# A change to a kernel

A Trainium2 kernel in raw Bass. Each change is traced through the code before it is run; then its result is given, and at the end why.

## The inputs

From the reference program:

~~~python
D_MODEL = 1024
BATCH = 1
SEQ = 256
DEPTH = 2
CHUNK = 64
Q_BLOCK = 128
PLE_DIM = 256
MLA_HEADS = 4
MLA_NOPE = 64
MLA_ROPE = 32
MLA_V = 64
MLA_Q_RANK = 192
MLA_KV_RANK = 128
ROPE_THETA = 10000.0
DIFF_HEADS = 4
DIFF_QK = 64
DIFF_V = 2 * DIFF_QK
SB_HEADS = 4
SB_D = 64
REL_BUCKETS = 32
REL_MAX_DIST = 128
N_EXPERTS = 16
N_GROUPS = 4
EXPERTS_PER_GROUP = N_EXPERTS // N_GROUPS
TOP_K = 2
D_EXPERT = 512
MLA_IN = MLA_Q_RANK + MLA_KV_RANK + MLA_ROPE
DIFF_IN = 2 * DIFF_HEADS * 2 * DIFF_QK + DIFF_HEADS * DIFF_V
SB_IN = 3 * SB_HEADS * SB_D
D_IN = MLA_IN + DIFF_IN + SB_IN
D_MIX = MLA_HEADS * MLA_V + DIFF_HEADS * DIFF_V + SB_HEADS * SB_D
DEEPNORM_ALPHA = (2 * DEPTH) ** 0.25
DEEPNORM_BETA = (8 * DEPTH) ** -0.25
EPS = 1e-5
NEG_INF = -1e30
N_META = 16
GRID_W = 64
BLOCK = 128
FRONT_PAD = BLOCK - N_META
EPS_2 = 1e-6
D_FF = 4 * D_MODEL
A_HEADS = 4
A_DK = 128
A_DV = 128
A_CHUNK = 64
A_CONV = 5
A_QKW = A_HEADS * A_DK
A_VW = A_HEADS * A_DV
B_HEADS = 8
B_KV = 2
def setup_inputs(seed=0):
    out = dict(first_inputs(seed))
    for name, value in second_inputs(seed + 1).items():
        if name != "x":
            out[name + "_2"] = value
    return out
def setup_inputs(seed=0):
    import zlib
    import numpy as np
    out = dict(_drawn_inputs(seed))
    spreads = {}
    factors = {'mla_q_norm': 8.0,
     'mla_kv_norm': 4.355,
     'attn_norm_g_2': 3.746,
     'a_out_norm_g_2': 6.909,
     'b_q_norm_g_2': 8.0,
     'b_k_norm_g_2': 8.0,
     'b_sink_2': 8.0,
     'c_q_norm_g_2': 8.0,
     'c_k_norm_g_2': 8.0}
    for name, (base, spread) in spreads.items():
        noise = np.random.default_rng([zlib.crc32(name.encode()), seed]).standard_normal(out[name].shape)
        drawn = base * np.exp(spread * noise) if base else spread * noise
        out[name] = __import__('jax').numpy.asarray(drawn.astype(out[name].dtype))
    for name, factor in factors.items():
        out[name] = (out[name] * factor).astype(out[name].dtype)
    return out
~~~

## The kernel

This version passes the check below. Parts that the changes do not touch are left out, as marked.

~~~python
import concourse.bass as bass
from concourse import mybir
from contextlib import ExitStack
import numpy as np
import math
F32 = mybir.dt.float32
F32R = mybir.dt.float32r
I32 = mybir.dt.int32
ALU = mybir.AluOpType
ACT = mybir.ActivationFunctionType
AX = mybir.AxisListType
P = 128
DM = 1024
KC = DM // P
S = 256
NT = S // P
# ... lines 17 to 49 left out
N_META, GRID_W, LEVELS = 16, 64, 7
HB = P // 2
BLOCKS = (slice(0, HB), slice(HB, P))
NT2 = NT + 1
LT = S + N_META
EPS2 = 1e-6
D_FF = 4 * DM
A_H, A_D, A_CONV = 4, 128, 5
A_W = A_H * A_D
NA = 3 * A_H
B_H, B_KV, B_HD, B_WIN = 8, 2, 64, 128
B_QW, B_KVW = B_H * B_HD, B_KV * B_HD
# ... lines 62 to 65 left out
BA = 4 * A_H
KVB = BA + 2 * B_KVW
TOKP = NT2 * P
def rows(t):
    return P if t < NT else N_META
def cols(t):
    return slice(t * P, t * P + rows(t))
def const_tables():
    parts, at, n = [], {}, 0
# ... lines 75 to 79 left out
        at[name] = (n, a.shape[1])
# ... lines 81 to 97 left out
    for lev in range(LEVELS):
# ... lines 99 to 104 left out
    cut = n
# ... lines 106 to 112 left out
    meta = np.arange(N_META) - N_META
# ... lines 114 to 117 left out
    for name, fn in (("ax_cos", np.cos), ("ax_sin", np.sin)):
# ... lines 119 to 122 left out
CONST, CAT, CONST1, CONST2 = const_tables()
EDGE_BUCKETS = [b for b, _ in sorted(T5_EDGES, key=lambda x: x[1])]
NSLOT = 6
SLOT_W = 4096
def program(nc, A, out):
    ctx = ExitStack()
    with ctx:
# ... lines 130 to 133 left out
        def sb_pair(name, n):
            at = (nc.sbuf_base + 31) // 32 * 32
            return sb(name, n), nc.alloc_sbuf_tensor_at(name + "_r", [P, n], F32R, offset=at)
        ps = ctx.enter_context(nc.psum_tensor("ps", [P, 8, 512], F32))
        ring, ring_r = sb_pair("ring", NSLOT * SLOT_W)
# ... lines 139 to 142 left out
        ln_par = sb("ln_par", 2 * DM)
# ... lines 144 to 156 left out
        def C(name):
            a, n = CAT[name]
            if a < CONST1:
                return consts[:, a:a + n]
            return ln_par[:, a - CONST1:a - CONST1 + n] if a < CONST2 else bias_t[:, a - CONST2:a - CONST2 + n]
        ident = C("ident")
# ... lines 163 to 267 left out
        qkvF = view(3312, NA * TOKP, pat="p (c s) -> p c s", c=NA)
        tzT = view(7920, A_H * LT, pat="p (c s) -> p c s", c=A_H)
        tqb = view(9456, NT2 * B_QW, pat="p (t n) -> p t n", t=NT2)
        tkvb = view(10992, NT2 * KVB, pat="p (t n) -> p t n", t=NT2)
        cacc = view(11808, 8 * LT, pat="p (c s) -> p c s", c=8)
        ktok = view(0, NT2 * A_W, pat="p (t h d) -> p t h d", t=NT2, h=A_H)
        vtok = view(1536, NT2 * A_W, pat="p (t h d) -> p t h d", t=NT2, h=A_H)
        qp = y_t[:, 0:NT2 * B_QW].rearrange("p (t n) -> p t n", t=NT2)
        WORK2 = 2 * SLOT_W
        def work(a, n, **kw):
            v = ring[:, WORK2 + a:WORK2 + a + n]
            if kw:
                v = v.rearrange(kw.pop("pat"), **kw)
            return v
        def heads(v):
# ... lines 283 to 295 stand in the diff
        resid = [heads(work(11264 + d * 512, 512)) for d in range(2)]
        vnew = [heads(work(12288 + d * 512, 512)) for d in range(2)]
        kdec = [heads(work(13312 + d * 512, 512)) for d in range(2)]
        oacc = work(14336, NT2 * A_W, pat="p (t n) -> p t n", t=NT2)
        sq_w = work(3 * SLOT_W, NT2 * (B_QW + B_KVW), pat="p (h d) -> p h d", d=B_HD)
        wo32 = work(14336, 4 * LT, pat="p (k s) -> p k s", k=4)
        qpT = work(0, 4 * LT, pat="p (h s) -> p h s", h=4)
        kpT = work(1088, LT)
        w_prob = [work(a, 4 * LT, pat="p (h w) -> p h w", h=4) for a in (1408, 2496, 6656)]
        w_pT = [work(a, 3 * 512, pat="p (b h q) -> p b h q", b=3, h=4) for a in (3584, 5120)]
# ... lines 306 to 319 left out
        uT_lo = h_r[:, 0:KC * LT].rearrange("p (k s) -> p k s", s=LT)
# ... lines 321 to 329 left out
        yw_hi, yd_hi = (view(a, 4 * LT, of=arena_r, pat="p (k s) -> p k s", k=4) for a in (9456, 0))
# ... lines 331 to 352 left out
        gcl, egc, edec, egl = tiny2(48), tiny2(24), tiny2(24), tiny2(24)
# ... lines 354 to 372 left out
        uT_ev = sem("uT_ev")
        pad_zero = sem("pad_zero")
        ab_mm, ab_ev = sem("ab_mm"), sem("ab_ev")
        conv_done, conv_act, sq_ready = sem("conv_done"), sem("conv_act"), sem("sq_ready")
        l2_mm, l2_log, l2_inv, l2_done = sem("l2_mm"), sem("l2_log"), sem("l2_inv"), sem("l2_done")
        s_taken = sem("s_taken")
        tok_mm, tok_ev = sem("tok_mm"), sem("tok_ev")
        qn_ready, qT2_mm, qT2_ev = sem("qn_ready"), sem("qT2_mm"), sem("qT2_ev")
        decay_dve, decay_act, gc_mm = (sem(n) for n in ("decay_dve", "decay_act", "gc_mm"))
        kk_mm, row_in, row_mm, dec_arg, dec_exp, u_init, t_mm, t_ev = (sem(n) for n in (
            "kk_mm", "row_in", "row_mm", "dec_arg", "dec_exp", "u_init", "t_mm", "t_ev"))
        bt_ready, x_mm, x_ev, vw_mm, ut_ready = (sem(n) for n in ("bt_ready", "x_mm", "x_ev", "vw_mm", "ut_ready"))
# ... lines 385 to 389 left out
        uT_full, uT_hi_ev, sq_hi, sq_full = (sem(n) for n in ("uT_full", "uT_hi_ev", "sq_hi", "sq_full"))
# ... lines 391 to 416 left out
        s_mm, s_ready, s_exp = sem("s_mm"), sem("s_ready"), sem("s_exp")
# ... lines 418 to 440 left out
        AB_GROUPS = [(s, j, None, P) for s in range(3) for j in range(4)] \
            + [(s, None, t, n) for s, n in ((5, KVB), (3, B_QW)) for t in range(NT2)] \
            + [(4, j, None, P) for j in range(A_H)]
        NAB = len(AB_GROUPS)
        NAB_FIRST = NAB - 2
# ... lines 446 to 448 left out
        SPLIT = LT // 2
        AB_LAST = [max(i for i, g in enumerate(AB_GROUPS) if g[0] == s) + 1 for s in range(6)]
        C_GROUPS = [(0, t, C_QW) for t in range(NT2)] + [(4 + half, t, 512 * half) for t in range(NT) for half in range(2)]
# ... lines 452 to 463 stand in the diff
        S_BASE = [4 * DEPTH, 4 * DEPTH + 2 * len(ATT[0])]
        P_BASE = [NT * DEPTH, NT * DEPTH + len(ATT[0])]
        base2 = [slot_count(n, DEPTH) for n in range(NSLOT)]
# ... lines 467 to 531 left out
        def _(sp):
# ... lines 533 to 593 left out
            ab_cols = [0, A_W, 2 * A_W, 4 * A_W + BA, 3 * A_W]
            for i, c0 in enumerate(ab_cols):
                wait_last_experts(DEPTH - 1, i)
                sp.dma_start(slot(i, KC), cols_of("w_in_ab", c0, 512)).then_inc(slot_full[i], 16)
            wait_last_experts(DEPTH - 1, 5)
# ... lines 599 to 606 stand in the diff
                if n % 2 == 0:
                    src = A["w_ff1"][L].rearrange("(k p) n -> p k n", p=P)[:, :, bass.ds(j * 512, 512)]
# ... lines 609 to 652 left out
        def _(pool):
# ... lines 654 to 657 left out
        def _(pe):
            def mm(o, lhsT, rhs, a, z):
                return pe.matmul(o, lhsT, rhs, start=a, stop=z)
# ... lines 661 to 681 left out
            for l in range(DEPTH):
# ... lines 683 to 943 left out
                def turn(R, r, i, more):
                    def both(bank, x, n, j, chunks):
# ... lines 946 to 1005 left out
            def project_out(L):
                n = FF_N[L]
                for u in range(8):
                    q = OUT_Q[L][u % 4]
                    if u < 4:
                        pe.wait_ge(uT_ev, OUT_X[L][u])
# ... lines 1012 to 1035 left out
            def residual_in():
                for g in OUT_ORDER:
                    half, tk = g % 2, g // 2
                    pe.wait_ge(res_ev, KC * DEPTH)
                    if 4 + g == MS_BANK[3]:
# ... lines 1041 to 1047 stand in the diff
                    if which == 0:
                        r, (a, b, c) = tile_rows(t), SCORE_BANK
                        if i > 0:
                            pe.wait_ge(s_taken, GRP * (i - 1) + 3)
                        mm(ps[0:r, a, 0:LT], q(t, g, 0), k(g), True, True)
                        if i == 0:
                            pe.wait_ge(dec_arg, 2 * NT2 - 1)
# ... lines 1055 to 1061 left out
                    for hd in range(GRP):
                        if i > 0:
                            pe.wait_ge(s_taken, GRP * (base - ATT_BASE[0] + i - 1) + hd + 1)
                        ins = mm(ps[0:tile_rows(t), hd, 0:LT], q(t, g, hd), k(g), True, True)
                    ins.then_inc(s_mm, 1)
                def turn(i):
                    t, _ = steps[i]
# ... lines 1069 to 1071 left out
                    pe.wait_ge(p_ready, P_BASE[which] + i + 1)
# ... lines 1073 to 1091 left out
                if later_queries:
                    later_queries()
                if gates:
                    gates(0)
                for i in range(len(steps) + 2):
                    if i + 1 < len(steps):
# ... lines 1098 to 1103 stand in the diff
                        turn(i - 1)
                    if i > 1:
                        weigh(i - 2)
# ... lines 1107 to 1111 left out
            def decay_sums():
                pe.wait_ge(decay_dve, 2)
# ... lines 1114 to 1117 left out
            def decay_rows(n):
# ... lines 1119 to 1122 left out
                def gates(t, d):
# ... lines 1124 to 1127 left out
                row(0, *gates(t0, d0)).then_inc(row_mm, 1)
                if n > 0:
                    pe.wait_ge(dec_arg, 2 * n)
                row(1, beta3[:, t0, d0 * 4:d0 * 4 + 4], ident)
                row(2, beta3[:, t1, d1 * 4:d1 * 4 + 4], ident).then_inc(row_in, 1)
                pe.wait_ge(dec_exp, 2 * n + 1)
                row(0, *gates(t1, d1)).then_inc(row_mm, 1)
# ... lines 1135 to 1141 left out
            for i, (s, j, t, n) in enumerate(AB_GROUPS[:NAB_FIRST]):
# ... lines 1143 to 1155 left out
                ins.then_inc(ab_mm, 1)
# ... lines 1157 to 1163 left out
            pe.wait_ge(ab_ev, NAB_FIRST)
# ... lines 1165 to 1176 left out
            def gate_half(n):
                i, j = NAB_FIRST + n // 2, A_H - 2 + n // 2
                if n == 0:
                    pe.wait_ge(dec_arg, 2 * NT2)
                elif n == 2:
                    pe.wait_ge(ab_ev, i)
                w = ring[:, 4 * SLOT_W:5 * SLOT_W].rearrange("p (k n) -> p k n", k=KC)
                for k in range(KC // 2 * (n % 2), KC // 2 * (n % 2) + KC // 2):
# ... lines 1185 to 1215 stand in the diff
                            for r in BLOCKS:
                                ins = mm(ps[r, xb, c], BTC[u][r, hd, :], T_[u][r, hd, :], True, True)
                        else:
# ... lines 1219 to 1226 stand in the diff
                            for r in BLOCKS:
                                ins = mm(ps[r, xb, c], XC[u][r, hd, :], UC[u][r, hd, :], True, True)
# ... lines 1229 to 1265 stand in the diff
                pe.wait_ge(st_ready, i - 1)
                for hd in range(A_H):
                    mm(ps[:, d, hd * P:(hd + 1) * P], qkvF[:, A_H + hd, tc], state[d][:, hd, :], True, True)
                for hd in range(A_H):
                    ins = mm(ps[:, 2 + d, hd * P:(hd + 1) * P], qkvF[:, hd, tc], state[d][:, hd, :], True, True)
# ... lines 1271 to 1302 left out
            def feed_forward(L):
# ... lines 1304 to 1348 left out
                def step(j, d, first=False, last=False):
# ... lines 1350 to 1390 left out
            def later_queries():
# ... lines 1392 to 1401 left out
        def _(act):
            chain = [0]
            def link(ins):
                ins.then_inc(act_chain, 1)
                chain[0] += 1
                act.wait_ge(act_chain, chain[0])
            def copy(o, i, scale=1.0):
                return act.activation(o, i, ACT.Copy, scale=scale)
# ... lines 1410 to 1419 left out
            def load_ln(n):
                l, which = n // 2, n % 2 + 1
# ... lines 1422 to 1444 left out
            for l in range(DEPTH):
# ... lines 1446 to 1462 left out
                def sides(first, end):
                    a, _ = CAT["t5_step"]
# ... lines 1465 to 1670 left out
            def attend(which, probs, pTs, tile_rows, between=None):
                steps, base = ATT[which], ATT_BASE[which]
                def exps(i):
                    t, g = steps[i]
                    r = tile_rows(t)
                    act.wait_ge(s_ready, base + i + 1)
                    if which == 0:
                        act.activation(sk2[0:r, 4 * i:4 * i + 4], sk2[0:r, 4 * i:4 * i + 4], ACT.Exp)
                    for hd in range(GRP):
                        c = 4 * i + hd
                        ins = act.activation(probs[i % 3][0:r, hd, :], probs[i % 3][0:r, hd, :], ACT.Exp,
                                             bias=nm2[0:r, c:c + 1], accum_out=sm2[0:r, c:c + 1])
                    ins.then_inc(s_exp, 1)
                def outputs(i):
                    t, g = steps[i]
                    n = GRP if which else GRP // 2
                    c = n * g
                    act.wait_ge(o_mm, base + i + 1)
                    copy((wo32, uT)[which][:, c:c + n, cols(t)], ps[:, 7, 0:n * tile_rows(t)].rearrange("p (c s) -> p c s", c=n)).then_inc(o_ev, 1)
                    if which == 1:
                        act.wait_ge(o_ev, base + i + 1)
                        copy(yc_hi[:, c:c + n, cols(t)], uT[:, c:c + n, cols(t)]).then_inc(uT_hi_ev, 1)
                exps(0)
                for i, (t, g) in enumerate(steps):
                    r = tile_rows(t)
                    if i + 1 < len(steps):
                        exps(i + 1)
                    if which == 0 and i in (2, 4):
                        n = NAB_FIRST + i // 2 - 1
                        act.wait_ge(ab_mm, n + 1)
                        copy(tzT[:, A_H - 2 + i // 2 - 1, :], ps[:, Z_BANK, 0:LT]).then_inc(ab_ev, 1)
                    act.wait_ge(pT_mm, base + i + 1)
                    for b in range(NT2):
                        ins = copy(pTs[i % 2][0:rows(b), b, :, 0:r], heads(ps[0:rows(b), 4 + b, :])[:, :, 0:r])
                    ins.then_inc(pT_ev, 1)
                    if between:
                        between(i)
                    if i > 0:
                        outputs(i - 1)
                outputs(len(steps) - 1)
            def out_high(L, u):
                if u % 4 == 0:
                    act.wait_ge(slot_full[OUT_SLOT[L][u // 4]], OUT_FULL[L][u // 4])
                act.wait_ge(unit_used, OUT_UNITS[L] + u + 1)
                copy(OUT_HI[L][u], out_unit(ring, L, u)).then_inc(hi_ready, 1)
# ... lines 1716 to 1745 left out
            for i, (s, j, t, n) in enumerate(AB_GROUPS[:NAB_FIRST]):
# ... lines 1747 to 1759 left out
                ins.then_inc(ab_ev, 1)
                c = i - 2
                if 0 <= c < NA:
                    act.wait_ge(conv_done, c + 1)
                    act.activation(qkvF[:, c, 0:S], cacc[:, c % 8, N_META:LT], ACT.Silu)
                    act.activation(qkvF[:, c, S:LT], cacc[:, c % 8, 0:N_META], ACT.Silu).then_inc(conv_act, 1)
# ... lines 1766 to 1768 left out
                for n in range(c, c + 1) if c < 4 else range(2 * c - 4, 2 * c - 2):
                    if n >= 0:
                        act.activation(cacc[:, n, :], qkvF[:, n, 0:LT], ACT.Square).then_inc(sq_ready, 1)
# ... lines 1772 to 1781 left out
            for t in range(NT2):
                copy(qpT[:, :, cols(t)], heads(ps[:, 4 + t, :])[:, :, 0:rows(t)]).then_inc(qT2_ev, 1)
            copy(kpT, ps[:, 7, 0:LT]).then_inc(qT2_ev, 1)
            act.wait_ge(l2_log, 2 * A_H)
# ... lines 1786 to 1824 stand in the diff
                n = FF_N[L]
                def high_part(U, n, d, q, j):
# ... lines 1827 to 1830 left out
                    copy(ff_hi[n % HI_BUFS], ff_unit(ring, d, q)).then_inc(hi_ready, 1)
# ... lines 1832 to 1839 left out
                if L == 0:
                    for t in range(NT2):
                        act.wait_ge(yT_ev, 4 * DEPTH + t + 1)
                        copy(yd_hi[:, :, cols(t)], uT[:, 0:A_H, cols(t)]).then_inc(uT_hi_ev, 1)
# ... lines 1844 to 1853 left out
                for c in range(KC):
                    act.wait_ge(uT_full, KC * (2 * L + 1) + c + 1)
                    copy(uT_hi[:, c, 0:n], uT[:, c, 0:n]).then_inc(uT_hi_ev, 1)
# ... lines 1857 to 1861 left out
                def step(j, d, first=False, last=False):
# ... lines 1863 to 1894 left out
        def _(dve):
            chain = [0]
            def link(ins):
                ins.then_inc(dve_chain, 1)
                chain[0] += 1
                dve.wait_ge(dve_chain, chain[0])
            def tt(o, a, b, op):
                return dve.tensor_tensor(o, a, b, op)
# ... lines 1903 to 1955 left out
            for l in range(DEPTH):
# ... lines 1957 to 2210 left out
                def select(col, r):
                    a, _ = CAT["iota"]
# ... lines 2213 to 2282 left out
            def attend(which, probs, tile_rows, between=None):
                steps, base = ATT[which], ATT_BASE[which]
# ... lines 2285 to 2392 left out
            dve.tensor_copy(tB[:, 0:1], g_t[:, 0:1]).then_inc(decay_dve, 1)
            dve.wait_ge(gc_mm, 1)
            link(dve.tensor_copy(gcl, ps[:, 3, 0:48]))
            tt(edec, gcl[:, 24:48], gcl[:, 0:24], ALU.subtract).then_inc(decay_dve, 1)
            def decays(n):
                for i, (t, d) in enumerate(DEC_PAIRS[n]):
# ... lines 2399 to 2401 left out
                    tt(DECB[t][d], DEC[t][d], heads(ps[:, 1 + i, :]), ALU.mult).then_inc(dec_arg, 1)
            decays(0)
            dve.wait_ge(ab_ev, 4 * 3 + 2 * NT2)
            link(ts(gqs[:, 0:B_HD], p_bq, B_HD ** -0.5, None, ALU.mult))
            w_q, w_k = [], []
            for t in range(NT2):
# ... lines 2408 to 2411 left out
                x = tkvb[:, t, BA:BA + B_KVW].rearrange("p (h d) -> p h d", d=B_HD)
# ... lines 2413 to 2415 left out
            decays(1)
            decays(2)
            def delta_inputs(i):
# ... lines 2419 to 2495 stand in the diff
            def first_residual(i):
                s, d, t = SCAN[i]
                tt(resid[d], vtok[:, t, :, :], per_head(beta_t, i), ALU.mult).then_inc(r_ready, 1)
            def next_residual(i):
                s, d, t = SCAN[i]
                dve.wait_ge(ks_mm, i - 1)
                link(tt(resid[d], heads(ps[:, d, :]), per_head(egc, i), ALU.mult))
# ... lines 2503 to 2518 left out
            def step_out(i):
# ... lines 2520 to 2522 left out
                if s == 0:
                    dve.tensor_copy(state[d], heads(ps[:, d, :])).then_inc(st_ready, 1)
                    link(dve.tensor_copy(O, heads(ps[:, 6 + d, :])))
                    return
                if s == 1:
                    tt(state[d], state[d], heads(ps[:, d, :]), ALU.add).then_inc(st_ready, 1)
                link(tt(O, O, heads(ps[:, 6 + d, :]), ALU.add))
            first_residual(0)
            first_residual(1)
# ... lines 2532 to 2537 stand in the diff
            decayed_keys(2)
            next_residual(3)
# ... lines 2540 to 2545 stand in the diff
            next_residual(5)
            from_state(4, False)
# ... lines 2548 to 2553 left out
            def low_of_delta(t):
                dve.wait_ge(uT_hi_ev, 1 + t + 1)
                tt(uT_lo[:, 0:A_H, cols(t)], uT[:, 0:A_H, cols(t)], yd_hi[:, :, cols(t)].bitcast(F32), ALU.subtract).then_inc(uT_ev, 1)
            for t in range(NT2):
                dve.wait_ge(yT_mm, t + 1)
                tt(uT[:, 0:A_H, cols(t)], ps[:, 2 * t, 0:A_H * rows(t)].rearrange("p (c s) -> p c s", c=A_H), tzT[:, :, cols(t)], ALU.mult).then_inc(yT_ev, 1)
# ... lines 2560 to 2562 left out
            def feed_forward(L):
# ... lines 2564 to 2568 left out
                def low_part(U, n, d, q):
                    dve.wait_ge(hi_ready, U + 1)
                    tt(ff_unit(ring_r, d, q), ff_unit(ring, d, q), ff_hi[n % HI_BUFS].bitcast(F32), ALU.subtract).then_inc(lo_ready, 1)
                def squares_of_relu(j, d):
# ... lines 2573 to 2576 left out
                    tt(fh_lo[d][:, :, 0:FF_N[L]], fh[d][:, :, 0:FF_N[L]], fh_hi[d][:, :, 0:FF_N[L]].bitcast(F32), ALU.subtract).then_inc(f1_ev, 4)
# ... lines 2578 to 2609 left out
                def step(j, d, first=False, last=False):
# ... lines 2611 to 2703 left out
~~~

## The check

Each version is built for the chip and then run in the instruction-level simulator with its race detector on. The run must end, and the outputs must be finite and agree with the reference within bounds. A version can fail by a data race, a semaphore race, a deadlock, NaN or inf, wrong values, a read of memory that it has not written, or a refusal by the build. The simulator fills memory that was never written with NaN and refuses most reads of bytes that still belong to an earlier tile.

## Change 1, to the kernel above

~~~diff
--- before.py
+++ after.py
@@ -283,13 +283,15 @@
             return v.rearrange("p (h d) -> p h d", h=4)
         U_ = [[heads(work((2 * t + d) * 512, 512)) for d in range(2)] for t in range(NT2)]
         QKT = [[heads(work(3072 + (2 * t + d) * 512, 512)) for d in range(2)] for t in range(NT2)]
-        X_ = [heads(work(7168 + u * 2048, 512)) for u in range(4)]
-        BT = [heads(work(7680 + u * 2048, 512)) for u in range(4)]
-        at_space = [work(6144 + u * 2048, 512) for u in range(4)] + [ring[:, 6144 + d * 512:6144 + (d + 1) * 512] for d in range(2)]
-        t_space = [work(6656 + u * 2048, 512) for u in range(4)] + [ring[:, 7168 + d * 512:7168 + (d + 1) * 512] for d in range(2)]
-        ATD, ATO = ([heads(v[:, a:a + 256]) for v in at_space] for a in (0, 256))
-        T_, UC = ([heads(v[:, a:a + 256]) for v in t_space] for a in (0, 256))
-        XC, BTC = ([heads(work(a + u * 2048, 256)) for u in (0, 1, 2, 3, 2, 3)] for a in (7168, 7680))
+        X_ = [heads(work(7168, 512))]
+        BT = [heads(work(7680 + u * 2048, 512)) for u in range(2)]
+        UNIT_AT = [(16, 17, 18, 0, 1, 2), (19, 20, 21, 3, 4, 5), (6, 7, 8, 9, 10, 11), (12, 13, 14, 15, 22, 23)]
+        ATD, UC, BTC, ATO, T_, XC = ([heads(work(8192 + 256 * UNIT_AT[u][i], 256)) for u in range(4)] for i in range(6))
+        NM = N_META
+        ATM, TM, UCM, XCM, BTM = (work(6144 + i * 8 * NM, 8 * NM)[0:NM, :].rearrange("p (d h n) -> p d h n", d=2, h=4) for i in range(5))
+        PSM_KK, PSM_KQ, PSM_X, PSM_V = 0, 64, 128, 256
+        def meta_rows(v):
+            return v.rearrange("p (d h s) -> p d h s", d=2, h=4)[0:NM, :, :, 0:NM]
         DEC = [[heads(ring[:, (2 * t + d) * 512:(2 * t + d + 1) * 512]) for d in range(2)] for t in range(NT2)]
         DECB = [[heads(ring[:, 3072 + (2 * t + d) * 512:3072 + (2 * t + d + 1) * 512]) for d in range(2)] for t in range(NT2)]
         state = [heads(work(10240 + d * 512, 512)) for d in range(2)]
@@ -452,12 +454,15 @@
         NCG = len(C_GROUPS)
         PREP = (2, 0, 1)
         DEC_PAIRS = [[(t, 0), (t, 1)] for t in PREP]
-        META_LEVELS = 4
-        FACTOR_UNITS = ((4, 5), (0, 1), (2, 3))
-        def group_units(chunks):
-            if len(chunks) == 1:
-                return [(chunks[0], d, 4 + d, d, 6 + d) for d in range(2)]
-            return [(t, d, 2 * i + d, 2 * i + d, 4 + 2 * i + d) for i, t in enumerate(chunks) for d in range(2)]
+        INV_UNITS = [(u // 2, u % 2, u) for u in range(4)]
+        META_AT = {3: 1, 4: 2, 5: 3}
+        COUPLED, META_INIT, QKT_DONE = 5, 6, 7
+        ZEROED, META_TURNED = 4 + 6, 4 + 6 + 1
+        def before_level(lev):
+            return 4 * (lev - 1) + max(0, lev - 3)
+        def bt_before(lev):
+            return 4 * (lev - 1) + (lev >= 3) + (lev >= 5)
+        INV_ALL = before_level(LEVELS)
         SCAN = [(s, d, ((2, 0, 1), (1, 0, 2))[d][s]) for s in range(3) for d in range(2)]
         ATT = [[(t, g) for t in range(NT2) for g in range(B_KV)], [(t, g) for t in range(NT) for g in range(C_KV)]]
         ATT_BASE = [4 * DEPTH, 4 * DEPTH + len(ATT[0])]
@@ -599,8 +604,7 @@
             w5 = ring[:, 5 * SLOT_W:5 * SLOT_W + KC * KVB].rearrange("p (k n) -> p k n", n=KVB)
             sp.dma_start(w5[:, :, 0:BA], cols_of("w_in_ab", 4 * A_W, BA)).then_inc(slot_full[5], 16)
             sp.dma_start(w5[:, :, BA:KVB], cols_of("w_in_ab", 4 * A_W + BA + B_QW, 2 * B_KVW)).then_inc(slot_full[5], 16)
-            sp.wait_ge(u_init, 2 * NT2)
-            sp.wait_ge(ut_ready, 2 * (META_LEVELS - 1))
+            sp.wait_ge(u_init, QKT_DONE)
             for half in range(2):
                 sp.dma_start(slot(half, KC), cols_of("w_out_ab", half * 512, 512)).then_inc(slot_full[half], 16)
             def ff_load(L, j, n, d):
@@ -1041,7 +1045,7 @@
                         pe.wait_ge(rs_ready, 2 * DEPTH)
                     for c in range(4):
                         mm(ps[:, 4 + g, c * P:(c + 1) * P], R[:, 4 * half + c, cols(tk)], ident, c == 0, False)
-            def attend(which, q, k, v, probs, pTs, kvw, tile_rows, later_queries=None, gates=None):
+            def attend(which, q, k, v, probs, pTs, kvw, tile_rows, later_queries=None, gates=None, before_turn=None):
                 steps, base = ATT[which], ATT_BASE[which]
                 def score(i):
                     t, g = steps[i]
@@ -1098,6 +1102,8 @@
                         if later_queries and i == 1:
                             pe.wait_ge(qT2_ev, 4 + 6)
                         score(i + 1)
+                    if before_turn:
+                        before_turn(i - len(steps) + 1)
                     if gates and i in (3, 4, 5):
                         gates(i - 2)
                     if 0 < i <= len(steps):
@@ -1185,31 +1191,75 @@
                     ins = mm(ps[:, Z_BANK, 0:LT], w[:, k, j * P:(j + 1) * P], uT[:, k, :], k == 0, k == KC - 1)
                 if n % 2:
                     ins.then_inc(ab_mm, 1)
+            def key_products(bank, t, q):
+                tc = slice(t * P, (t + 1) * P)
+                for hd in range(A_H):
+                    ins = mm(ps[:, bank, hd * P:(hd + 1) * P], qkvF[:, A_H + hd, tc], qkvF[:, A_H * (1 - q) + hd, tc], True, True)
+                ins.then_inc(kk_mm, 1)
+            def first_keys(i):
+                if i == 0:
+                    pe.wait_ge(l2_done, 2 * A_H)
+                    pe.wait_ge(s_ready, ATT_BASE[1])
+                    key_products(0, 0, 0)
+                elif i == 1:
+                    key_products(1, 1, 0)
             attend(0, lambda t, g, hd: qpT[64 * g:64 * g + 64, hd, cols(t)], lambda g: kpT[64 * g:64 * g + 64, :],
-                   lambda b, g: tkvb[0:rows(b), b, BA + B_KVW + g * B_HD:BA + B_KVW + (g + 1) * B_HD], w_prob, w_pT, B_HD, rows, gates=gate_half)
-            def key_products(ti):
-                tc = slice(PREP[ti] * P, (PREP[ti] + 1) * P)
-                for hd in range(A_H):
-                    mm(ps[:, 2 * ti, hd * P:(hd + 1) * P], qkvF[:, A_H + hd, tc], qkvF[:, A_H + hd, tc], True, True)
-                for hd in range(A_H):
-                    ins = mm(ps[:, 2 * ti + 1, hd * P:(hd + 1) * P], qkvF[:, A_H + hd, tc], qkvF[:, hd, tc], True, True)
-                ins.then_inc(kk_mm, 1)
-            def turn_factors(ti):
-                for d in range(2):
-                    pe.wait_ge(u_init, 2 * ti + d + 1)
+                   lambda b, g: tkvb[0:rows(b), b, BA + B_KVW + g * B_HD:BA + B_KVW + (g + 1) * B_HD], w_prob, w_pT, B_HD, rows, gates=gate_half,
+                   before_turn=first_keys)
+            def turn_factors(units):
+                for t, d, u in units:
+                    pe.wait_ge(u_init, u + 1)
                     for hd in range(A_H):
                         for r in BLOCKS:
-                            ins = mm(ps[r, (6, 2, 4)[ti] + d, hd * HB:(hd + 1) * HB], UC[FACTOR_UNITS[ti][d]][r, hd, :], ident[r, r], True, True)
+                            ins = mm(ps[r, 4 + u, hd * HB:(hd + 1) * HB], UC[u][r, hd, :], ident[r, r], True, True)
                     ins.then_inc(t_mm, 1)
-            def inverse_level(units, lev, levels, step, turned):
-                for i, (t, d, u, xb, wb) in enumerate(units):
-                    n = step + i
+            def each_meta(fn):
+                for d in range(2):
+                    for hd in range(A_H):
+                        ins = fn(d, hd, (d * A_H + hd) * NM)
+                return ins
+            def meta_products():
+                tc = slice(NT * P, NT * P + NM)
+                pe.wait_ge(u_init, COUPLED)
+                for q, at in ((0, PSM_KK), (1, PSM_KQ)):
+                    for hd in range(A_H):
+                        ins = mm(ps[0:NM, 0, at + hd * NM:at + (hd + 1) * NM], qkvF[:, A_H + hd, tc], qkvF[:, A_H * (1 - q) + hd, tc], True, True)
+                ins.then_inc(kk_mm, 1)
+            def turn_meta():
+                pe.wait_ge(u_init, META_INIT)
+                each_meta(lambda d, hd, c: mm(ps[0:NM, 0, PSM_X + c:PSM_X + c + NM], UCM[:, d, hd, :], ident[0:NM, 0:NM], True, True)).then_inc(t_mm, 1)
+            def meta_couplings(lev):
+                pe.wait_ge(bt_ready, {3: 9, 4: 18, 5: 23}[lev])
+                pe.wait_ge(t_ev, META_TURNED)
+                if lev > 3:
+                    pe.wait_ge(ut_ready, before_level(lev))
+                each_meta(lambda d, hd, c: mm(ps[0:NM, 0, PSM_X + c:PSM_X + c + NM], BTM[:, d, hd, :], TM[:, d, hd, :], True, True)).then_inc(x_mm, 1)
+            def meta_updates(lev):
+                pe.wait_ge(x_ev, before_level(lev) + 5)
+                ins = each_meta(lambda d, hd, c: mm(ps[0:NM, 0, PSM_V + c:PSM_V + c + NM], XCM[:, d, hd, :], UCM[:, d, hd, :], True, True))
+                if META_AT[lev] < 3:
+                    ins = each_meta(lambda d, hd, c: mm(ps[0:NM, 0, PSM_X + c:PSM_X + c + NM], UCM[:, d, hd, :], XCM[:, d, hd, :], True, True))
+                ins.then_inc(vw_mm, 1)
+            def tokens_of(n):
+                if n == 0:
+                    pe.wait_ge(u_init, QKT_DONE)
+                if n >= 2:
+                    pe.wait_ge(tok_ev, n - 1)
+                t, part = n // 2, n % 2
+                for hd in range(A_H):
+                    ins = pe.transpose(ps[:, 1 + 2 * part, hd * P:(hd + 1) * P], qkvF[:, (1 + part) * A_H + hd, t * P:(t + 1) * P], ident)
+                ins.then_inc(tok_mm, 1)
+            def inverse_level(lev):
+                for i, (t, d, u) in enumerate(INV_UNITS):
+                    xb = 4 + u
+                    if lev == 1 and i in (0, 2):
+                        turn_factors(INV_UNITS[i:i + 2])
                     if lev < LEVELS - 1:
-                        pe.wait_ge(bt_ready, n + 1)
+                        pe.wait_ge(bt_ready, bt_before(lev) + i + 1)
                     if lev == 1:
-                        pe.wait_ge(t_ev, turned)
+                        pe.wait_ge(t_ev, i + 1)
                     else:
-                        pe.wait_ge(ut_ready, n - len(units) + 1)
+                        pe.wait_ge(ut_ready, before_level(lev - 1) + i + 1)
                     for hd in range(A_H):
                         c = slice(hd * HB, (hd + 1) * HB)
                         if lev < LEVELS - 1:
@@ -1219,8 +1269,17 @@
                             near, far = BLOCKS[d], BLOCKS[1 - d]
                             ins = mm(ps[far, xb, c], ATO[u][near, hd, :], T_[u][near, hd, :], True, True)
                     ins.then_inc(x_mm, 1)
-                for i, (t, d, u, xb, wb) in enumerate(units):
-                    pe.wait_ge(x_ev, step + i + 1)
+                if lev == 1:
+                    pe.wait_ge(ab_ev, NAB)
+                    key_products(2, 0, 1)
+                if lev == 2:
+                    turn_meta()
+                if lev in META_AT:
+                    meta_couplings(lev)
+                    tokens_of(2 * lev - 6)
+                for i, (t, d, u) in enumerate(INV_UNITS):
+                    xb = 4 + u
+                    pe.wait_ge(x_ev, before_level(lev) + i + 1)
                     for hd in range(A_H):
                         c = slice(256 + hd * HB, 256 + (hd + 1) * HB)
                         if lev < LEVELS - 1:
@@ -1229,37 +1288,23 @@
                         else:
                             near, far = BLOCKS[d], BLOCKS[1 - d]
                             ins = mm(ps[near, xb, c], XC[u][far, hd, :], U_[t][d][far, hd, far], True, True)
-                    if lev < levels - 1:
+                    if lev < LEVELS - 1:
                         for hd in range(A_H):
                             for r in BLOCKS:
-                                ins = mm(ps[r, wb, hd * HB:(hd + 1) * HB], UC[u][r, hd, :], XC[u][r, hd, :], True, True)
+                                ins = mm(ps[r, xb, hd * HB:(hd + 1) * HB], UC[u][r, hd, :], XC[u][r, hd, :], True, True)
                     ins.then_inc(vw_mm, 1)
-            pe.wait_ge(l2_done, 2 * A_H)
-            pe.wait_ge(s_ready, ATT_BASE[1])
-            key_products(0)
-            key_products(1)
+                if lev == 1:
+                    key_products(3, 1, 1)
+                    meta_products()
+                if lev in META_AT:
+                    meta_updates(lev)
+                    tokens_of(2 * lev - 5)
             pe.wait_ge(pT_ev, ATT_BASE[1])
             pe.wait_ge(o_ev, ATT_BASE[1])
-            for t in range(NT2):
-                for part in range(2):
-                    n = 2 * t + part
-                    if n >= 4:
-                        pe.wait_ge(tok_ev, n - 3)
-                    for hd in range(A_H):
-                        ins = pe.transpose(ps[:, 4 + n % 4, hd * P:(hd + 1) * P], qkvF[:, (1 + part) * A_H + hd, t * P:(t + 1) * P], ident)
-                    ins.then_inc(tok_mm, 1)
-            pe.wait_ge(tok_ev, 6)
-            key_products(2)
-            meta, both = group_units((2,)), group_units((0, 1))
-            turn_factors(0)
-            inverse_level(meta, 1, META_LEVELS, 0, 2)
-            turn_factors(1)
-            inverse_level(meta, 2, META_LEVELS, 2, 2)
-            turn_factors(2)
-            inverse_level(meta, 3, META_LEVELS, 4, 2)
             for lev in range(1, LEVELS):
-                inverse_level(both, lev, LEVELS, 6 + 4 * (lev - 1), 6)
-            pe.wait_ge(ut_ready, 6 + 4 * (LEVELS - 1))
+                inverse_level(lev)
+            pe.wait_ge(ut_ready, INV_ALL)
+            pe.wait_ge(t_ev, ZEROED)
             def with_state(i):
                 s, d, t = SCAN[i]
                 tc = slice(t * P, (t + 1) * P)
@@ -1786,39 +1831,56 @@
             act.activation(cacc[:, :, :], cacc[:, :, :], ACT.Exp, scale=-0.5).then_inc(l2_inv, 1)
             attend(0, w_prob, w_pT, rows)
             act.wait_ge(o_ev, ATT_BASE[1])
-            copy(yw_hi, wo32).then_inc(uT_hi_ev, 1)
-            for n in range(6):
+            def factors_out(units):
+                for t, d, u in units:
+                    act.wait_ge(t_mm, u + 1)
+                    copy(T_[u], heads(ps[:, 4 + u, 0:256])).then_inc(t_ev, 1)
+            def level_out(units, lev):
+                for t, d, u in units:
+                    act.wait_ge(x_mm, before_level(lev) + u + 1)
+                    r = slice(0, P) if lev < LEVELS - 1 else BLOCKS[1 - d]
+                    copy(XC[u][r], heads(ps[r, 4 + u, 0:256])).then_inc(x_ev, 1)
+            def meta_out(to):
+                return copy(to.rearrange("p d h n -> p (d h) n"), ps[0:NM, 0, PSM_X:PSM_X + 8 * NM].rearrange("p (e n) -> p e n", n=NM))
+            def tokens_out(n):
                 act.wait_ge(tok_mm, n + 1)
-                copy((ktok, vtok)[n % 2][:, n // 2, :, :], heads(ps[:, 4 + n % 4, :])).then_inc(tok_ev, 1)
-            act.wait_ge(decay_dve, 3)
-            act.activation(egc, gcl[:, 0:24], ACT.Exp)
-            act.activation(egl, gcl[:, 24:48], ACT.Exp)
-            act.activation(edec, edec, ACT.Exp).then_inc(decay_act, 1)
-            def factors_out(ti, units):
-                for d, u in enumerate(units):
-                    act.wait_ge(t_mm, 2 * ti + d + 1)
-                    copy(T_[u], heads(ps[:, (6, 2, 4)[ti] + d, 0:256])).then_inc(t_ev, 1)
-            def level_out(units, step, lev):
-                for i, (_, d, u, xb, _) in enumerate(units):
-                    act.wait_ge(x_mm, step + i + 1)
-                    r = slice(0, P) if lev < LEVELS - 1 else BLOCKS[1 - d]
-                    copy(XC[u][r], heads(ps[r, xb, 0:256])).then_inc(x_ev, 1)
-            meta, both = group_units((2,)), group_units((0, 1))
-            factors_out(0, FACTOR_UNITS[0])
-            level_out(meta, 0, 1)
-            factors_out(1, FACTOR_UNITS[1])
-            level_out(meta, 2, 2)
-            factors_out(2, FACTOR_UNITS[2])
-            level_out(meta, 4, 3)
-            for lev in range(1, LEVELS):
-                level_out(both, 6 + 4 * (lev - 1), lev)
-                if lev >= 3:
-                    out_high(0, lev - 3)
+                copy((ktok, vtok)[n % 2][:, n // 2, :, :], heads(ps[:, 1 + 2 * (n % 2), :])).then_inc(tok_ev, 1)
+            def empty_blocks():
+                none = C("chunk_mask")[:, P:2 * P]
+                for v in (work(2048, 1024), work(5120, 1024)):
+                    copy(v.rearrange("p (e s) -> p e s", s=P), none.unsqueeze(1).to_broadcast([P, 8, P])).then_inc(t_ev, 1)
+                for t, d, u in INV_UNITS:
+                    near, far = BLOCKS[d], BLOCKS[1 - d]
+                    copy(U_[t][d][far, :, near], none[far, 0:HB].unsqueeze(1).to_broadcast([HB, A_H, HB])).then_inc(t_ev, 1)
+            factors_out(INV_UNITS[0:2])
+            level_out(INV_UNITS[0:2], 1)
+            factors_out(INV_UNITS[2:4])
+            level_out(INV_UNITS[2:4], 1)
+            empty_blocks()
+            for lev in range(2, LEVELS):
+                level_out(INV_UNITS, lev)
+                if lev == 2:
+                    act.wait_ge(t_mm, 5)
+                    meta_out(TM).then_inc(t_ev, 1)
+                    copy(yw_hi, wo32).then_inc(uT_hi_ev, 1)
+                    act.wait_ge(decay_dve, 3)
+                    act.activation(egc, gcl[:, 0:24], ACT.Exp)
+                    act.activation(egl, gcl[:, 24:48], ACT.Exp)
+                    act.activation(edec, edec, ACT.Exp).then_inc(decay_act, 1)
+                if lev in META_AT:
+                    act.wait_ge(x_mm, before_level(lev) + 5)
+                    meta_out(XCM).then_inc(x_ev, 1)
+                    tokens_out(2 * lev - 6)
+                    tokens_out(2 * lev - 5)
+                if lev >= 5:
+                    out_high(0, lev - 5)
             act.wait_ge(ab_ev, NAB)
             act.activation(tzT, tzT, ACT.Silu).then_inc(z_silu, 1)
             for i, (s, d, t) in enumerate(SCAN):
                 act.wait_ge(vn_mm, i + 1)
                 copy(vnew[d], heads(ps[:, 4 + d, :])).then_inc(vn_ev, 1)
+                if i in (1, 3):
+                    out_high(0, 2 + i // 2)
             log_exp_table()
             root_of_squares(0, NT2 * A_H)
             def feed_forward(L):
@@ -2419,77 +2481,111 @@
                 dve.wait_ge(l2_inv, 1)
                 for c in range(2 * i, min(2 * i + 2, 2 * A_H)):
                     stt(qkvF[:, c, 0:LT], qkvF[:, c, 0:LT], A_D ** -0.5 if c < A_H else 1.0, cacc[:, c, :], ALU.mult, ALU.mult).then_inc(l2_done, 1)
-            attend(0, w_prob, rows, delta_inputs)
             def level_mask(lev, d):
                 return C(f"level{lev}_{'fwd' if d == 0 else 'bwd'}").unsqueeze(1).to_broadcast([P, A_H, HB])
             def out_low(L, u):
                 dve.wait_ge(hi_ready, OUT_UNITS[L] + u + 1)
                 tt(out_unit(ring_r, L, u), out_unit(ring, L, u), OUT_HI[L][u].bitcast(F32), ALU.subtract).then_inc(lo_ready, 1)
-            def factors(ti, units):
-                t = PREP[ti]
-                dve.wait_ge(kk_mm, ti + 1)
-                kk = heads(ps[:, 2 * ti, :])
-                for d, u in enumerate(units):
+            def factors(t):
+                dve.wait_ge(kk_mm, t + 1)
+                kk = heads(ps[:, t, :])
+                units = INV_UNITS[2 * t:2 * t + 2]
+                for _, d, u in units:
                     for r in BLOCKS:
-                        tt(ATD[u][r], DECB[t][d][r, :, r], kk[r, :, r], ALU.mult)
-                    if t < NT:
-                        near, far = BLOCKS[d], BLOCKS[1 - d]
-                        tt(ATO[u][near], DECB[t][d][near, :, far], kk[near, :, far], ALU.mult)
-                    ins = tt(QKT[t][d], DEC[t][d], heads(ps[:, 2 * ti + 1, :]), ALU.mult)
+                        ins = tt(ATD[u][r], DECB[t][d][r, :, r], kk[r, :, r], ALU.mult)
                 link(ins)
-                for d, u in enumerate(units):
+                for _, d, u in units:
                     ins = tt(UC[u], ATD[u], level_mask(0, d), ALU.mult)
                 link(ins)
-                for d, u in enumerate(units):
+                for _, d, u in units:
                     tt(UC[u], eye_pair, UC[u], ALU.subtract).then_inc(u_init, 1)
-            def empty_blocks():
-                for t in range(NT2):
-                    for d in range(2):
-                        near, far = BLOCKS[d], BLOCKS[1 - d]
-                        dve.memset(U_[t][d][far, :, near], 0.0)
-                        if t == NT:
-                            dve.memset(U_[t][d][near, :, far], 0.0)
-            def block_factors(units, lev):
-                for _, d, u, _, _ in units:
-                    tt(BTC[u], ATD[u], level_mask(lev, d), ALU.mult).then_inc(bt_ready, 1)
-            def level_sums(units, lev, levels, step):
-                for i, (t, d, u, xb, wb) in enumerate(units):
+                for _, d, u in units:
+                    block_factor(d, u, 1)
+            def block_factor(d, u, lev):
+                tt(BTC[u], ATD[u], level_mask(lev, d), ALU.mult).then_inc(bt_ready, 1)
+            def beside_attention(i):
+                delta_inputs(i)
+                if i == len(ATT[0]) - 2:
+                    dve.wait_ge(dec_arg, 2 * NT2)
+                    factors(0)
+                elif i == len(ATT[0]) - 1:
+                    dve.wait_ge(ab_mm, NAB)
+                    factors(1)
+            attend(0, w_prob, rows, beside_attention)
+            def couplings():
+                for t, d, u in INV_UNITS:
+                    near, far = BLOCKS[d], BLOCKS[1 - d]
+                    ins = tt(ATO[u][near], DECB[t][d][near, :, far], heads(ps[:, t, :])[near, :, far], ALU.mult)
+                ins.then_inc(u_init, 1)
+            def meta_mask(lev):
+                a, _ = CAT[f"level{lev}_fwd"]
+                m = ln_par[0:NM, a - CONST1:a - CONST1 + 2 * HB].rearrange("p (d n) -> p d n", d=2)[:, :, 0:NM]
+                return m.unsqueeze(2).to_broadcast([NM, 2, A_H, NM])
+            def meta_ps(at):
+                return ps[0:NM, 0, at:at + 8 * NM].rearrange("p (d h n) -> p d h n", d=2, h=4)
+            def meta_product(at):
+                return ps[0:NM, 0, at:at + 4 * NM].rearrange("p (h n) -> p h n", h=4).unsqueeze(1).to_broadcast([NM, 2, A_H, NM])
+            def meta_factors():
+                dve.wait_ge(kk_mm, 5)
+                link(tt(ATM, meta_rows(ring[:, 5120:6144]), meta_product(PSM_KK), ALU.mult))
+                dve.wait_ge(t_ev, ZEROED)
+                tt(meta_rows(work(5120, 1024)), meta_rows(ring[:, 2048:3072]), meta_product(PSM_KQ), ALU.mult)
+                tt(BTM, ATM, meta_mask(1), ALU.mult).then_inc(bt_ready, 1)
+                link(tt(UCM, ATM, meta_mask(0), ALU.mult))
+                eye_m = ident[0:NM, 0:NM].unsqueeze(1).to_broadcast([NM, 8, NM])
+                u = UCM.rearrange("p d h n -> p (d h) n")
+                tt(u, eye_m, u, ALU.subtract).then_inc(u_init, 1)
+            def meta_sums(lev):
+                m = META_AT[lev]
+                dve.wait_ge(vw_mm, before_level(lev) + 5)
+                if m < 3:
+                    tt(BTM, ATM, meta_mask(m + 1), ALU.mult).then_inc(bt_ready, 1)
+                    tt(TM, TM, meta_ps(PSM_X), ALU.subtract)
+                    tt(UCM, UCM, meta_ps(PSM_V), ALU.subtract).then_inc(ut_ready, 1)
+                else:
+                    tt(meta_rows(work(2048, 1024)), UCM, meta_ps(PSM_V), ALU.subtract).then_inc(ut_ready, 1)
+            def decayed_queries(t):
+                dve.wait_ge(kk_mm, t + 3)
+                for d in range(2):
+                    ins = tt(QKT[t][d], DEC[t][d], heads(ps[:, 2 + t, :]), ALU.mult)
+                return ins
+            def level_sums(lev):
+                for t, d, u in INV_UNITS:
                     if lev > 1:
-                        dve.wait_ge(ut_ready, step + i + 1 - len(units))
-                    dve.wait_ge(vw_mm, step + i + 1)
-                    v = heads(ps[:, xb, 256:512])
-                    if lev < levels - 1:
-                        tt(T_[u], T_[u], heads(ps[:, wb, 0:256]), ALU.subtract)
+                        dve.wait_ge(ut_ready, before_level(lev - 1) + u + 1)
+                    dve.wait_ge(vw_mm, before_level(lev) + u + 1)
+                    v, w = heads(ps[:, 4 + u, 256:512]), heads(ps[:, 4 + u, 0:256])
+                    near, far = BLOCKS[d], BLOCKS[1 - d]
                     if lev == LEVELS - 1:
-                        near, far = BLOCKS[d], BLOCKS[1 - d]
                         ts(U_[t][d][near, :, far], v[near], -1.0, None, ALU.mult).then_inc(ut_ready, 1)
-                    elif lev == min(levels - 1, LEVELS - 2):
-                        tt(U_[t][d][BLOCKS[0], :, BLOCKS[0]], UC[u][BLOCKS[0]], v[BLOCKS[0]], ALU.subtract)
-                        tt(U_[t][d][BLOCKS[1], :, BLOCKS[1]], UC[u][BLOCKS[1]], v[BLOCKS[1]], ALU.subtract).then_inc(ut_ready, 1)
+                        continue
+                    tt(T_[u], T_[u], w, ALU.subtract)
+                    if lev == LEVELS - 2:
+                        for r in BLOCKS:
+                            ins = tt(U_[t][d][r, :, r], UC[u][r], v[r], ALU.subtract)
+                        ins.then_inc(ut_ready, 1)
                     else:
                         tt(UC[u], UC[u], v, ALU.subtract).then_inc(ut_ready, 1)
-                    if lev < levels - 1 and lev < LEVELS - 2:
-                        block_factors(units[i:i + 1], lev + 1)
-            meta, both = group_units((2,)), group_units((0, 1))
-            dve.wait_ge(dec_arg, 2 * NT2)
-            factors(0, FACTOR_UNITS[0])
-            block_factors(meta, 1)
-            factors(1, FACTOR_UNITS[1])
-            level_sums(meta, 1, META_LEVELS, 0)
-            empty_blocks()
-            factors(2, FACTOR_UNITS[2])
-            level_sums(meta, 2, META_LEVELS, 2)
-            level_sums(meta, 3, META_LEVELS, 4)
-            block_factors(both, 1)
-            for lev in range(1, LEVELS):
-                if lev == 1:
-                    dve.wait_ge(uT_hi_ev, 1)
-                    dve.wait_ge(ab_mm, NAB)
-                    tt(uT_lo[:, A_H:KC, :], wo32, yw_hi.bitcast(F32), ALU.subtract).then_inc(uT_ev, 1)
-                elif lev >= 4:
-                    out_low(0, lev - 4)
-                level_sums(both, lev, LEVELS, 6 + 4 * (lev - 1))
-            dve.wait_ge(ut_ready, 6 + 4 * (LEVELS - 1))
+                        block_factor(d, u, lev + 1)
+            couplings()
+            level_sums(1)
+            meta_factors()
+            decayed_queries(0)
+            level_sums(2)
+            decayed_queries(1).then_inc(u_init, 1)
+            level_sums(3)
+            meta_sums(3)
+            dve.wait_ge(uT_hi_ev, 1)
+            dve.wait_ge(ab_mm, NAB)
+            tt(uT_lo[:, A_H:KC, :], wo32, yw_hi.bitcast(F32), ALU.subtract).then_inc(uT_ev, 1)
+            level_sums(4)
+            meta_sums(4)
+            level_sums(5)
+            meta_sums(5)
+            out_low(0, 0)
+            level_sums(6)
+            dve.wait_ge(ut_ready, INV_ALL)
+            dve.wait_ge(tok_ev, 6)
             def per_head(x, i):
                 s, d, t = SCAN[i]
                 return x[:, t * 8 + d * 4:t * 8 + d * 4 + 4].unsqueeze(2).to_broadcast(shape4)
@@ -2532,6 +2628,7 @@
             dve.wait_ge(decay_act, 2)
             decayed_keys(0)
             decayed_keys(1)
+            out_low(0, 1)
             step_out(0)
             step_out(1)
             next_residual(2)
@@ -2540,6 +2637,7 @@
             decayed_keys(3)
             from_state(2, True)
             from_state(3, False)
+            out_low(0, 2)
             step_out(2)
             step_out(3)
             next_residual(4)
~~~

### Trace

1. The diff, hunk by hunk.
 - Views: `X_` and `BT` shrink. `UNIT_AT` puts six 256-column factors per unit at work 8192 to 14336. The meta chunk gets `ATM`, `TM`, `UCM`, `XCM`, `BTM` on 16 partitions from work 6144.
 - Constants: `INV_UNITS`, `META_AT`, `before_level`, `bt_before`, `INV_ALL`, `ZEROED`, `META_TURNED`.
 - SP: the slot 0/1 loads now wait for `u_init` 7.
 - PE `attend`: a `before_turn` hook issues the key products into banks 0 and 1.
 - PE inverse: one loop over levels 1 to 6, banks 4 to 7 for the units, bank 0 for the meta chunk, banks 1 and 3 for token transposes. Semaphores are `kk_mm`, `t_mm`, `x_mm`, `vw_mm`, `tok_mm`.
 - ACT: `factors_out`, `level_out`, `empty_blocks`, meta copies and token copies, with `out_high` moved.
 - DVE: factors inside attention, then `couplings`, `meta_factors`, `level_sums`, `meta_sums`, and `out_low` moved.

2. Space. `WORK2` is 8192, so slot 4 (ring 16384 to 20480) is work 8192 to 12288, and slot 5 starts at work 12288. Does a unit overwrite the z weights of slot 4 while `gate_half` still reads them? Units 0 and 1 keep `ATD`, `UC`, `BTC` at indices 16 to 21, which is work 12288 to 13824, in slot 5. Units 2 and 3 use indices 6 to 8 and 12 to 14, in slot 4, but `factors(1)` comes after `dve.wait_ge(ab_mm, NAB)`. `T_` and `XC` are written by ACT after its own `ab_mm` wait at i = 4, where n + 1 = NAB. The overlap is ordered.

3. `UNIT_AT` names indices 0 to 23 once each: 16,17,18,0,1,2; 19,20,21,3,4,5; 6 to 11; 12 to 15,22,23. No two factors share columns. The top is 8192 + 24·256 = 14336, where `wo32` begins. The meta views need 5·128 = 640 columns, 6144 to 6784, over `w_pT[1]` and `w_prob[2]`; their first write follows `kk_mm` 5, which PE issues after its `o_ev` wait.

4. `u_init`. `factors(0)` and `factors(1)` give 4, `couplings` gives 5 (`COUPLED`), `meta_factors` 6 (`META_INIT`), and `decayed_queries(1).then_inc(u_init, 1)` 7 (`QKT_DONE`). SP overwrites ring 0 to 8192 after 7. The last readers of `DEC` and `DECB` are `couplings`, the meta reads of ring 5120 to 6144 and 2048 to 3072 and the two `decayed_queries`, all at or before that increment on DVE, which the Trainium skill's PSUM page lists as a strict FIFO.

5. `kk_mm`. `first_keys` gives 1 and 2; at level 1 `key_products(2, 0, 1)` gives 3, `key_products(3, 1, 1)` gives 4, `meta_products` gives 5. DVE waits t + 1 in `factors`, t + 3 in `decayed_queries`, and 5 in `meta_factors`. All match.

6. `t_ev`. `factors_out` gives 4, `empty_blocks` adds 2 + 4 to reach 10 = `ZEROED`, and the `TM` copy gives 11 = `META_TURNED`. `t_mm` reaches 4 from units and 5 from `turn_meta`; ACT waits 5 before the copy. These agree.

7. `bt_ready`. Level 1 factors 1 to 4; `level_sums(1)` 5 to 8; meta 9; `level_sums(2)` 10 to 13; `level_sums(3)` 14 to 17; `meta_sums(3)` 18; `level_sums(4)` 19 to 22; `meta_sums(4)` 23. `bt_before` gives 0, 4, 9, 13, 18 for levels 1 to 5, and the meta waits are 9, 18, 23. Each wait names the right factor.

8. Does `before_level` count what precedes each level? Every level has four units, and levels 3, 4, 5 add one for the meta chunk. True counts before levels 1 to 6 are 0, 4, 8, 13, 18, 23. The formula `4 * (lev - 1) + max(0, lev - 3)` gives 0, 4, 8, 12 + 1 = 13, 16 + 2 = 18, 20 + 3 = 23. Unit waits on `x_mm`, `x_ev`, `vw_mm` and `ut_ready` fit through level 6, and meta waits of `before_level(lev) + 5` are 13, 18, 23.

9. `INV_ALL = before_level(LEVELS)` evaluates the formula one past the last level. `LEVELS` is 7, so it is 4·6 + max(0, 4) = 24 + 4 = 28. Is there a 28th `ut_ready` increment? Level 6 is not a key of `META_AT`, so it has no meta turn.
 - `level_sums(lev)` for 1 to 4: one increment per unit on the `UC` subtraction, 16.
 - Level 5: `ins.then_inc(ut_ready, 1)` once per unit, 4, total 20.
 - Level 6: `ts(...)` once per unit, then `continue`, 4, total 24.
 - `meta_sums(3)`, `(4)`, `(5)`: one branch each, one increment each, total 27.

10. Could a left-out line supply the missing one? The removed code waited for `6 + 4 * (LEVELS - 1)` = 30, and its own increments were 3 meta levels of 2 units plus 6 levels of 4 units, 30 exactly. The final wait therefore equalled the increments in printed lines, with no sign of another source; DVE's printed tail after its wait (`first_residual`, `step_out`) increments other semaphores. The count stands at 27.

11. The waiters are `pe.wait_ge(ut_ready, INV_ALL)` after the level loop and `dve.wait_ge(ut_ready, INV_ALL)` after `level_sums(6)`. DVE, the only printed producer, has already issued its last increment when it blocks at 27 against 28. PE blocks on the same value. ACT then stops at `vn_mm` 1 in the scan loop.

12. Other places, briefly. `empty_blocks` takes zeros from `C("chunk_mask")[:, P:2 * P]`; the table's lines are left out, so its contents cannot be confirmed. Bank 0 is reused for the meta chunk after `u_init` 5, when `couplings` has read it. Token banks 1 and 3 are taken after `u_init` 7, when DVE has read them, and `tok_ev` n − 1 guards each reuse. Moved `out_low(0, 1)` and `(0, 2)` wait for `hi_ready`; their ACT copies come at level 6 and after i = 1 in the scan, which DVE's own scan steps reach without a printed cycle.

13. The levels themselves run through with matched counts. The fault in steps 9 to 11 does not depend on schedule: the largest reachable `ut_ready` is 27 and two engines wait for 28. A hang before the delta scan is the forecast.

Verdict before the run: it deadlocks (chance of passing: 3 in 100).

### Result

The version deadlocked.

~~~text
DeadlockException: Deadlock detected!
simulate(): machine quiescent with 17 timeline(s) still parked — deadlock:
  core 0 I-10351: parked on SemWait { wait: SyncWait { sync_type: semaphore, id: 133, ant_name: Some("ut_ready"), wait_mode: sem_ge_imm, wait_value: Some(28), wait_reg: None }, receive_overhead_ns: 11 }
  core 0 I-11172: parked on SemWait { wait: SyncWait { sync_type: semaphore, id: 96, ant_name: Some("barrier_Pool_Activation_PE_DVE_SP_gather"), wait_mode: sem_ge_imm, wait_value: Some(4), wait_reg: None }, receive_overhead_ns: 8 }
  core 0 I-360: parked on SemWait { wait: SyncWait { sync_type: semaphore, id: 143, ant_name: Some("yT_mm"), wait_mode: sem_ge_imm, wait_value: Some(3), wait_reg: None }, receive_overhead_ns: 0 }
  core 0 I-4041: parked on SemWait { wait: SyncWait { sync_type: semaphore, id: 133, ant_name: Some("ut_ready"), wait_mode: sem_ge_imm, wait_value: Some(28), wait_reg: None }, receive_overhead_ns: 12 }
  core 0 I-7516: parked on SemWait { wait: SyncWait { sync_type: semaphore, id: 136, ant_name: Some("vn_mm"), wait_mode: sem_ge_imm, wait_value: Some(1), wait_reg: None }, receive_overhead_ns: 8 }
[cut]
~~~

## Trying a fix

Steps 8 to 11 found this fault. Both I-10351 and I-4041 wait for `ut_ready` 28, the value of `INV_ALL`, against 27 increments. `vn_mm` 1 and `yT_mm` 3 follow from that. The list is cut. The total must be the count before level 6 plus its four units.

~~~diff
--- before.py
+++ after.py
@@ -463,5 +463,5 @@
         def bt_before(lev):
             return 4 * (lev - 1) + (lev >= 3) + (lev >= 5)
-        INV_ALL = before_level(LEVELS)
+        INV_ALL = before_level(LEVELS - 1) + len(INV_UNITS)
         SCAN = [(s, d, ((2, 0, 1), (1, 0, 2))[d][s]) for s in range(3) for d in range(2)]
         ATT = [[(t, g) for t in range(NT2) for g in range(B_KV)], [(t, g) for t in range(NT) for g in range(C_KV)]]
~~~

`before_level(6)` is 23 and `INV_UNITS` has four entries, so both waits ask for 27, the last increment of level 6. No wait inside the levels changes. The new risk is what the deadlock hid: the scan now runs over the factor space, with `out_high` and `out_low` moved into it, and the zeros from `chunk_mask` and the meta masks rest on left-out lines. The printed orders of the scan show no cycle, so passing is likely. Chance of passing: 82 in 100.

The patched version passed the check.

The pass confirms a reachable total of 27; the patched version was not run on a chip. The patch cures the fault, adds no order and gives up nothing. `before_level` itself still returns 28 for level 7 and could be mended there, though no printed line now asks for it. The waiter on `yT_mm` 3 stands in left-out lines, so its tie to the fault is likely, not shown. No hunk was tested alone.

## Why change 1 failed

The rule is arithmetic from the code: a `wait_ge` above the total of all increments never ends. `max(0, lev - 3)` adds one meta turn for each level from 3 on, but `META_AT` stops at 5. Before the change the total was written out from the same level counts as the increments. A chip would hang too: the Trainium skill's page on hangs names unsatisfiable semaphore waits as a usual cause.

The trace in hindsight. The forecast was right, and the cause is the real one. Step 9 decided it. Step 10 closed the escape through a left-out increment, and step 11 foretold where ACT would stop.

Recounted, steps 4 to 8 hold. Step 12 left the contents of `chunk_mask` open, because the table's lines are left out. The patched version differs only in the definition of `INV_ALL`, so in the simulator that doubt and those on the moved `out_low` and the reuse of banks 0, 1 and 3 are settled.

To carry over. When a closed formula for a running semaphore count is also used one step past the loop as the total, evaluate it there and compare it with a tally of every increment; being right at each inner level does not make the total right.
